# A change to a kernel

A Trainium2 kernel in raw Bass. Each change is traced through the code before it is run; then its result is given, and at the end why.

## The inputs

From the reference program:

~~~python
D_MODEL = 1024
BATCH = 1
SEQ = 256
DEPTH = 2
DEC_BATCH = 8
DEC_SEQ = 16
PAST_LEN = 256
CHUNK = 64
N_A = DEPTH // 2
N_B = DEPTH - N_A
GMLP_BLOCK = 128
D_GATE = 2 * D_MODEL
N_SG = 8
SG_W = D_GATE // N_SG
N_HEADS = 8
NOPE_DIM = 64
ROPE_DIM = 32
V_DIM = 64
Q_RANK = 384
KV_RANK = 256
ROPE_THETA = 10000.0
Q_BLOCK = 128
SCALE = (NOPE_DIM + ROPE_DIM) ** -0.5
N_EGROUPS = 4
EXPERTS_PER_GROUP = 4
N_EXPERTS = N_EGROUPS * EXPERTS_PER_GROUP
TOP_K = 2
D_EXPERT = 512
EPS = 1e-6
NEG = -1e30
kernel_name = 'yoco_gmlp_mla_hmoe_stream_step'
~~~

The reference program's inputs, by name, type and shape:

~~~text
x_prompt: float32 [1, 256, 1024]
x_sample: float32 [8, 16, 1024]
cache_ckv: float32 [8, 256, 256]
cache_krope: float32 [8, 256, 32]
norm_mix: float32 [2, 1024]
norm_ffn: float32 [2, 1024]
gm_w_in: float32 [1, 1024, 4096]
gm_b_in: float32 [1, 4096]
gm_ln_g: float32 [1, 2048]
gm_ln_b: float32 [1, 2048]
gm_w_s: float32 [1, 8, 128, 128]
gm_b_s: float32 [1, 8, 128]
gm_w_out: float32 [1, 2048, 1024]
gm_b_out: float32 [1, 1024]
kv_norm: float32 [1024]
w_dkv: float32 [1024, 288]
kv_a_norm: float32 [256]
k_rope_norm: float32 [32]
w_uk: float32 [256, 8, 64]
w_uv: float32 [256, 8, 64]
k_nope_norm: float32 [64]
w_dq: float32 [1, 1024, 384]
q_a_norm: float32 [1, 384]
w_uq: float32 [1, 384, 8, 96]
q_nope_norm: float32 [1, 64]
q_rope_norm: float32 [1, 32]
w_o: float32 [1, 512, 1024]
moe_w_group: float32 [2, 1024, 4]
moe_b_group: float32 [2, 4]
moe_w_expert: float32 [2, 1024, 16]
moe_b_expert: float32 [2, 16]
moe_w1: float32 [2, 16, 1024, 512]
moe_w3: float32 [2, 16, 1024, 512]
moe_w2: float32 [2, 16, 512, 1024]
~~~

## The kernel

This version passes the check below. Parts that the changes do not touch are left out, as marked.

~~~python
from contextlib import ExitStack
import numpy as np
import concourse.bass as bass
from concourse import mybir
ALU = mybir.AluOpType
ACT = mybir.ActivationFunctionType
AX = mybir.AxisListType
F32 = mybir.dt.float32
F32R = mybir.dt.float32r
I32 = mybir.dt.int32
U32 = mybir.dt.uint32
P = 128
TILES = 3
SAMPLE = 2
TOK = TILES * P
D = 1024
KD = D // P
DG = 2048
# ... lines 19 to 21 left out
SEQ, DECB, DECS, PAST = 256, 8, 16, 256
CHUNK = 64
HEADS, NOPE, ROPE, VD = 8, 64, 32, 64
QK = NOPE + ROPE
QR, KVR = 384, 256
SCALE = QK ** -0.5
# ... lines 28 to 35 left out
CAP = 72
# ... lines 37 to 41 left out
N_IN, N_OUT = 8, 4
V_STORED, LAT_STORED = 16, 16 + 96
M_MOE = [N_IN + N_OUT, N_IN + N_OUT + 3 * NE]
C_ID, C_UP, C_ONE = 0, 128, 256
C_COS, C_SIN = 384, 384 + TILES * 16
C_MASK = C_SIN + TILES * 16
C_RANKW = C_MASK + 128
C_IOTA = C_RANKW + 16
C_HEADS = C_IOTA + 16
C_OWN = C_HEADS + 224
C_EPS = C_OWN + 240
C_SLOT = C_EPS + 1
CONST_W = C_SLOT + CAP
# ... lines 55 to 76 left out
def build(nc, A, O):
    top = ExitStack()
    with top:
        def sem(name):
            return top.enter_context(nc.semaphore(name))
        def sb(name, shape, dt=F32, scope=top):
            return scope.enter_context(nc.sbuf_tensor(name, shape, dt))
# ... lines 84 to 86 left out
        const = sb("const", [P, CONST_W])
        ident, upper, ones = const[:, C_ID:C_ID + P], const[:, C_UP:C_UP + P], const[:, C_ONE:C_ONE + P]
# ... lines 89 to 96 left out
        ps = top.enter_context(nc.psum_tensor("ps", [P, 8, 512], F32))
# ... lines 98 to 101 left out
        def dve_link(v, ins):
            steps["dve"] += 1
            ins.then_inc(dve_step, 1)
            v.wait_ge(dve_step, steps["dve"])
# ... lines 106 to 133 left out
        def split_product(pe, m, outs, xh, xl, wh, wl, nk, halves, start=True, stop=True):
# ... lines 135 to 181 left out
        v_mean, v_square, v_ready, h_mixed = map(sem, ["v_mean", "v_square", "v_ready", "h_mixed"])
# ... lines 183 to 199 left out
        def gm_sync(sp):
# ... lines 201 to 208 left out
            for m in range(1, N_IN + N_OUT):
                if m >= 2:
                    sp.wait_ge(w_used, m - 1)
                src = in_weights(m) if m < N_IN else out_weights(m - N_IN)
# ... lines 213 to 356 left out
        def gm_scalar(a):
            a.wait_ge(ws_zeroed, 1)
            for t in range(TILES):
                a.wait_ge(ld_h[t], 16)
                act_link(a, nc.scalar.activation(squares[:, 0:D], h[:, t], ACT.Square, accum_out=stat[:, 0, t:t + 1]))
                nc.scalar.activation(stat[:, 1, t:t + 1], stat[:, 0, t:t + 1], ACT.Sqrt, bias=gmst[:, 19:20],
                                     scale=1.0 / D).then_inc(rms_ready, 1)
# ... lines 364 to 369 left out
            for m in range(N_V):
# ... lines 371 to 375 left out
                if m == 3:
                    a.wait_ge(v_mean, 1)
                    for t in range(TILES):
                        nc.scalar.activation(squares, vv[:, t], ACT.Square, bias=gmst[:, 12 + t:13 + t],
                                             accum_out=gmst[:, 15 + t:16 + t]).then_inc(v_square, 1)
                        a.wait_ge(v_square, t + 1)
                    nc.scalar.activation(gmst[:, 15:18], gmst[:, 15:18], ACT.Sqrt, bias=gmst[:, 19:20],
                                         scale=1.0 / DG).then_inc(rms_ready, 1)
# ... lines 384 to 584 left out
        both = sb("rt_both", [P, 2, TILES, NE], F32, moe)
# ... lines 586 to 599 left out
        moe.close()
        xT_rows = [rows[:, 3], spare[:, 0], rows[:, 3]]
        y_rows = [rows[:, i] for i in range(4)] + [spare[:, i] for i in range(2)]
        BX, BA, BB, BH, BY, BR = 0, 2, 3, 4, 5, 7
        pad_written = sem("pad_written")
        rt_xn, rt_xT, rt_xTc, rt_logits = sem("rt_xn"), sem("rt_xT"), sem("rt_xTc"), sem("rt_logits")
        rt_exp, rt_picked, rt_rank = sem("rt_expd"), sem("rt_pickd"), sem("rt_rankd")
        rt_hot = sem("rt_hotd")
# ... lines 608 to 615 left out
        def at_least(eng, s, n):
            if not isinstance(n, int) or n > 0:
                eng.wait_ge(s, n)
# ... lines 619 to 730 left out
        def first_max(v, x, n, out, value, key):
            shape = [P, TILES, n]
# ... lines 733 to 747 left out
        def route_vector(v, l):
# ... lines 749 to 781 left out
            shape = [P, TILES, NE]
# ... lines 783 to 800 left out
        def expert_hot(v, e):
            shape = [P, TILES, CAP]
            nc.vector.tensor_tensor(hot[:, e], const[:, C_SLOT:C_SLOT + CAP].unsqueeze(1).to_broadcast(shape),
                                    spot[:, :, e].unsqueeze(2).to_broadcast(shape), ALU.is_equal).then_inc(rt_hot, 1)
# ... lines 805 to 828 left out
        def route_scalar(a, l):
            def square(t):
                a.wait_ge(h_mixed, TILES * l + t + 1)
                act_link(a, nc.scalar.activation(squares_junk[:], h[:, t], ACT.Square, accum_out=stat[:, 0, t:t + 1]))
            def xT_copy(t):
                n = TILES * l + t
                a.wait_ge(rt_xT, n + 1)
                if t == 2:
                    a.wait_ge(rt_logits, n - 1)
                nc.scalar.activation(xT_rows[t].rearrange("p (b n) -> p b n", b=2), ps[:, 2 * t:2 * t + 2], ACT.Copy
                                     ).then_inc(rt_xTc, 1)
            square(0)
            square(1)
            xT_copy(0)
# ... lines 843 to 845 left out
            nc.scalar.activation(stat[:, 1, 0:TILES], stat[:, 0, 0:TILES], ACT.Sqrt, bias=const[:, C_EPS:C_EPS + 1],
                                 scale=1.0 / D).then_inc(rms_ready, 1)
# ... lines 848 to 851 left out
            nc.scalar.activation(ex[:], ex[:], ACT.Exp).then_inc(rt_exp, 1)
        def route_tensor(pe, l):
            if l == 0:
                pe.wait_ge(ld_route, 16 * 8)
            def transpose_rows(t):
                pe.wait_ge(rt_xn, TILES * l + t + 1)
                for k in range(KD):
                    last = nc.tensor.transpose(ps[:, 2 * t + k // 4, (k % 4) * P:(k % 4 + 1) * P],
                                               rows[:, t, k * P:(k + 1) * P], ident)
                last.then_inc(rt_xT, 1)
            def logits(t):
                pe.wait_ge(rt_xTc, TILES * l + t + 1)
                for k in range(KD):
                    last = nc.tensor.matmul(ps[:, BR, 32 * t:32 * t + NT], xT_rows[t][:, k * P:(k + 1) * P],
# ... lines 866 to 886 left out
        def moe_split_h(a, l, j, hi, r, q):
# ... lines 888 to 893 left out
            nc.scalar.activation(w_hi[hi][:], w_raw[slot], ACT.Copy).then_inc(wh_ready, 1)
        def moe_split_l(v, l, j, hi, r):
            slot = SLOT[l][r]
            v.wait_ge(wh_ready, M_MOE[l] + j + 2)
            nc.vector.tensor_tensor(w_lo[slot], w_raw[slot], w_hi[hi][:].bitcast(F32), ALU.subtract).then_inc(wl_ready, 1)
# ... lines 899 to 902 left out
        def moe_scalar(a, l):
            E0 = NE * l
            def x_high(e, par):
                a.wait_ge(xT_done, E0 + e + 1)
                nc.scalar.activation(x_part(xsplit[par][0]), x_banks(), ACT.Copy).then_inc(xh_ready, 1)
# ... lines 908 to 911 left out
            def y_copy(e, par):
# ... lines 913 to 916 left out
                nc.scalar.activation(rows[0:CAP, 2 + par].rearrange("p (b n) -> p b n", b=2), ps[0:CAP, BY:BY + 2],
                                     ACT.Copy).then_inc(y_out, 1)
            def store_y(e, par):
# ... lines 920 to 922 left out
                a.dma_start(yrows[bass.ds(row, CAP), :], rows[0:CAP, 2 + par, :]).then_inc(y_stored, 16)
            x_high(0, 0)
            def step(e, par, m):
                a.wait_ge(w_used, M_MOE[l] + (1 if is_first(e) else 3 * e))
                at_least(a, hid_done, E0 + e)
                nc.scalar.activation(sil[:], ps[0:CAP, BA], ACT.Silu).then_inc(silu_done, 1)
                if not is_first(e):
                    hidden_high(e - 1)
                moe_split_h(a, l, *([3, 0, 3, 0] if is_first(e) else [3 * e + 2, 2, 5 if par else 2, m]))
                if is_last(e):
                    y_copy(e - 1, 1 - par)
                    store_y(e - 1, 1 - par)
                    return
                x_high(e + 1, 1 - par)
                if is_first(e):
                    moe_split_h(a, l, 4, 1, 4, 0)
                else:
                    moe_split_h(a, l, 3 * e + 3, 0, 0 if par else 3, m + par)
                    y_copy(e - 1, 1 - par)
                    moe_split_h(a, l, 3 * e + 4, 1, 1 if par else 4, m + par)
                    store_y(e - 1, 1 - par)
# ... lines 944 to 963 left out
        def moe_vector(v, l):
# ... lines 965 to 978 left out
            def step(e, par, m):
                if not is_first(e):
                    hidden_low(e - 1)
                moe_split_l(v, l, *([3, 0, 3] if is_first(e) else [3 * e + 2, 2, 5 if par else 2]))
                v.wait_ge(w_used, M_MOE[l] + (2 if is_first(e) else 3 * e + 1))
                v.wait_ge(silu_done, E0 + e + 1)
                nc.vector.tensor_tensor(hid[:].rearrange("q (k p) -> q k p", k=KE), by_slice(sil[:], KE), by_slice(ps[0:CAP, BB], KE),
                                        ALU.mult).then_inc(hid_done, 1)
                if is_last(e):
                    return
                x_low(e + 1, 1 - par)
                if is_first(e):
                    moe_split_l(v, l, 4, 1, 4)
                else:
                    moe_split_l(v, l, 3 * e + 3, 0, 0 if par else 3)
                    moe_split_l(v, l, 3 * e + 4, 1, 1 if par else 4)
# ... lines 995 to 1010 left out
        def moe_tensor(pe, l):
# ... lines 1012 to 1047 left out
            def step(e, par, m):
                f = is_first(e)
                pe.wait_ge(xl_ready, E0 + e + 1)
                at_least(pe, silu_done, E0 + e)
                product_x(e, par, *([0, 0, 0] if f else [3 * e - 1, 2, 2 if par else 5]), BA).then_inc(w_used, 1)
                if not f:
                    transpose_hidden(e - 1)
                at_least(pe, hid_done, E0 + e)
                product_x(e, par, *([1, 1, 1] if f else [3 * e, 0, 3 if par else 0]), BB).then_inc(w_used, 1)
                if f:
                    gather_x(1)
                elif not is_last(e):
                    transpose_x(e + 1, 1 - par)
                if not f:
                    product_y(e - 1, 3 * e + 1, 1, 4 if par else 1)
# ... lines 1063 to 1068 left out
            with pe.Fori(0, EXTRA) as i:
                with pe.If(n_over > i):
# ... lines 1071 to 1092 left out
                                                    moe_w_view(raw[:, 2], KE)[:, k, c * 512:c * 512 + 512],
                                                    start=k == 0, stop=k == KE - 1)
# ... lines 1095 to 1106 stand in the diff
        wukT = pcT[0:QK].rearrange("p s h b q -> p (s h b q)").rearrange("p (h n) -> p h n", h=HEADS)
        gain2 = sb("at_gain", [P, D], F32, at)
        work = sb("at_work", [P, 4, D], F32, at)
        oT = sb("at_oT", [P, 4, TOK], F32, at)
        c_sb = sb("at_c", [P, TILES, KVR + ROPE], F32, at)
        q_sb = sb("at_q", [P, TILES, HEADS, QK], F32, at)
# ... lines 1113 to 1118 left out
        qT = sb("at_qT", [QK, 2, HEADS, P], F32, at)
        qTs = gain2[0:QK].rearrange("p (b n) -> p b n", b=DECB)
        cqT = sb("at_cqT", [P, 3, P], F32, at)
        kst = sb("at_kstat", [P, 2, HEADS], F32, at)
        kcat = sb("at_kcat", [P, 2, HEADS, QK], F32, at)
        cq_sb = kcat[:].rearrange("p a h n -> p (a h n)")[:, 0:TILES * QR].rearrange("p (t n) -> p t n", t=TILES)
        kTp = raw[0:QK, 1, 0:HEADS * SEQ].rearrange("p (h k) -> p h k", h=HEADS)
        vp = raw[:, 1, HEADS * SEQ:HEADS * SEQ + 2 * HEADS * VD].rearrange("p (t n) -> p t n", t=2)
# ... lines 1127 to 1140 stand in the diff
        uq_end = QR // P * HEADS * QK
        w_uq = raw[:, 2, 0:uq_end].rearrange("p (k n) -> p k n", k=QR // P)
# ... lines 1143 to 1148 left out
        uk_T, uk_Tc, ch_T, ch_c, ch_K, ch_sq, ch_ssq, ch_rms, ch_rinv = map(
            sem, ["uk_T", "uk_Tc", "ch_T", "ch_cd", "ch_K", "ch_sqd", "ch_ssq", "ch_rmsd", "ch_rinvd"])
# ... lines 1151 to 1158 stand in the diff
            sem, ["at_lat", "at_cqn", "at_cqTd", "at_cqTc", "at_qd", "at_qc"])
        at_qn, at_qT, at_qTc = sem("at_qn"), sem("at_qTd"), sem("at_qTc")
        at_T, at_cTc, at_kv, at_sq, at_red, at_ms, at_rt = map(
            sem, ["at_T", "at_cTc", "at_kv", "at_sqd", "at_red", "at_ms", "at_rt"])
        at_v, at_kcat, at_KT, at_kT = sem("at_v"), sem("at_kcatd"), sem("at_KT"), sem("at_kTd")
        at_sc, at_p1, at_e, at_p2, at_PTc, at_pv, at_o = map(
# ... lines 1165 to 1176 stand in the diff
                         ).then_inc(ld_cache[half], 16)
            sp.dma_start(cst[:, n, KVR:], A["cache_krope"].rearrange("b (t p) r -> p (b t) r", p=P)[:, n]
# ... lines 1179 to 1194 left out
        def at_pool(g):
# ... lines 1196 to 1201 left out
            g.dma_start(g_qk[0:NOPE, 0:1], A["q_nope_norm"][0].rearrange("(n a) -> n a", a=1),
                        allow_slow_non_contiguous=True).then_inc(ld_atg, 16)
# ... lines 1204 to 1209 stand in the diff
            g.dma_start(O[4].rearrange("b s r -> (b s) r"), c_sb[:, SAMPLE, 0:KVR]).then_inc(stored, 16)
            g.dma_start(O[5].rearrange("b s r -> (b s) r"), kr[:, SAMPLE, :]).then_inc(stored, 16)
        def mean_square_rows(v, x, a, b, st):
            n, w = x.shape[1], b - a
# ... lines 1214 to 1217 left out
        def scale_rows(v, x, a, b, st, gain_row=None):
            y = x[:, :, a:b]
            shape = [P, x.shape[1], b - a]
# ... lines 1221 to 1239 left out
        def at_vector(v):
            inverse_rms(v, work[:, 0])
            v.wait_ge(ld_kvg, 32)
            for t in range(TILES):
                if t:
                    v.wait_ge(at_xT, 2 * t)
                norm_rows(t, work[:, 0]).then_inc(at_xn, 1)
# ... lines 1247 to 1251 left out
            nc.vector.memset(krT[0:NOPE], 0.0).then_inc(pads_zeroed, 1)
            nc.vector.memset(wukT[NOPE:QK], 0.0).then_inc(pads_zeroed, 1)
# ... lines 1254 to 1268 left out
            nc.vector.tensor_copy(c_sb[:, SAMPLE, KVR:], kr[:, SAMPLE]).then_inc(at_lat, 1)
# ... lines 1270 to 1285 left out
            shape = [P, TILES, HEADS, 16]
            qr_ = q_sb[:, :, :, NOPE:QK]
            tmpq = work[:, 0, 0:TILES * HEADS * ROPE].rearrange("p (t h c) -> p t h c", t=TILES, h=HEADS)
            rotate(v, qr_, tmpq, cos3.unsqueeze(2).to_broadcast(shape), sin3.unsqueeze(2).to_broadcast(shape), shape)
# ... lines 1290 to 1305 stand in the diff
            nc.vector.tensor_copy(oT[VD:P, :, SEQ:], o3[VD:P, :, 1]).then_inc(at_o, 1)
            moe_split_l(v, 1, 0, 0, 0)
            moe_split_l(v, 1, 1, 1, 1)
            v.wait_ge(stored, LAT_STORED)
            dve_link(v, nc.vector.memset(picked[:, TILES].bitcast(F32), 0.0))
# ... lines 1311 to 1317 stand in the diff
            nc.vector.tensor_scalar(rinv[:, 4 * half:4 * half + 4, 0:KC], ps[:, 6:8].rearrange("p b (x k) -> p (b x) k", x=2),
                                    1.0 / NOPE, EPS, ALU.mult, ALU.add).then_inc(ch_rms, 1)
        def inverse_key_rms(v, half):
# ... lines 1321 to 1342 stand in the diff
            nc.vector.tensor_reduce(kst[:, n], sq[:].rearrange("p (h d) -> p h d", h=HEADS), AX.X, ALU.add
                                    ).then_inc(at_red, 1)
# ... lines 1345 to 1347 left out
            nc.vector.reciprocal(kst[:, n], kst[:, n]).then_inc(at_rt, 1)
            nc.vector.tensor_copy(kcat[:, n, :, NOPE:], kr[:, n].unsqueeze(1).to_broadcast([P, HEADS, ROPE])
                                  ).then_inc(at_kcat, 1)
# ... lines 1351 to 1391 stand in the diff
                                 ps[0:NOPE, 0:4].rearrange("p b n -> p (b n)"), ACT.Copy).then_inc(uk_Tc, 1)
            def cache_copies(b):
                a.wait_ge(ch_T, b + 1)
                nc.scalar.activation(cTs[:, bass.ds(b, 1)].rearrange("p a s k -> p (a s k)"), ps[:, 0], ACT.Copy
                                     ).then_inc(ch_c, 1)
                nc.scalar.activation(krT[NOPE:QK, bass.ds(b, 1)].rearrange("p a k -> p (a k)"), ps[NOPE:QK, 1, 0:KC],
                                     ACT.Copy).then_inc(ch_c, 1)
# ... lines 1399 to 1411 left out
            for t in range(TILES):
                if t == 1:
                    roots_of_keys(a, 0)
                for i in range(2):
# ... lines 1416 to 1418 left out
                    nc.scalar.activation(work[:, 2 + i].rearrange("p (b n) -> p b n", b=2), ps[:, 2 * i:2 * i + 2],
                                         ACT.Copy).then_inc(at_xc, 1)
                a.wait_ge(at_proj, t + 1)
                nc.scalar.activation(c_sb[:, t], ps[:, 4, 0:KVR + ROPE], ACT.Copy).then_inc(at_projc, 1)
                nc.scalar.activation(cq_sb[:, t], ps[:, 5, 0:QR], ACT.Copy).then_inc(at_projc, 1)
# ... lines 1424 to 1428 left out
            for t in range(TILES):
# ... lines 1430 to 1432 left out
                nc.scalar.activation(cqT[:], ps[:, 6, 0:QR].rearrange("p (k t) -> p k t", k=3), ACT.Copy).then_inc(at_cqTc, 1)
# ... lines 1434 to 1439 left out
            nc.scalar.activation(cTn[:].rearrange("p s k -> p (s k)"), ps[:, 6, 0:2 * P], ACT.Copy).then_inc(nw_copy, 1)
# ... lines 1441 to 1449 stand in the diff
                else:
                    nc.scalar.activation(qTs.rearrange("p b (h q) -> p h b q", h=HEADS),
                                         src.rearrange("p (h b q) -> p h b q", h=HEADS, b=DECB), ACT.Copy,
# ... lines 1453 to 1482 stand in the diff
        at_PTx = sem("at_PTx")
        def roots_of_keys(a, half):
# ... lines 1485 to 1493 stand in the diff
                nc.scalar.activation(cT[:, n], ps[:, 0, 0:KVR].rearrange("p (k t) -> p k t", k=2), ACT.Copy
                                     ).then_inc(at_cTc, 1)
            def kT_copy(n):
                a.wait_ge(at_KT, n + 1)
                nc.scalar.activation(kTp[:, :, n * P:(n + 1) * P].rearrange("p (b h) n -> p b h n", b=2),
                                     ps[0:QK, 4:6].rearrange("p b (h n) -> p b h n", h=4), ACT.Copy,
                                     scale=g_qk[:, 1:2]).then_inc(at_kT, 1)
            c_copy(0)
            for n in range(NEW):
# ... lines 1503 to 1505 left out
                nc.scalar.activation(vp[:, n], ps[:, 3], ACT.Copy).then_inc(at_v, 1)
# ... lines 1507 to 1513 left out
        def at_tensor(pe):
# ... lines 1515 to 1538 left out
            def prepare(b, par):
# ... lines 1540 to 1545 left out
                for hp in range(4):
                    if hp % 2 == 0 and b:
                        pe.wait_ge(ch_sq, 2 * b + hp // 2 - 1)
# ... lines 1549 to 1604 left out
            nc.tensor.transpose(ps[0:QK, 6, 2 * P:3 * P], c_sb[:, SAMPLE, KVR - NOPE:], ident).then_inc(nw_product, 1)
            pe.wait_ge(nw_copy, 2)
            pe.wait_ge(at_v, NEW)
# ... lines 1608 to 1613 left out
            for hp in range(4):
# ... lines 1615 to 1636 stand in the diff
                        last = nc.tensor.matmul(ps[:, 2 * s + hh // 4, (hh % 4) * P:(hh % 4 + 1) * P],
# ... lines 1638 to 1693 stand in the diff
                    last = nc.tensor.matmul(ps[:, hh // 4, (hh % 4) * P:(hh % 4 + 1) * P],
                                            w_uv[:, s, (hh // 2) * P:(hh // 2 + 1) * P],
# ... lines 1696 to 1706 stand in the diff
            def turn(n):
                at_least(pe, at_cTc, n)
# ... lines 1709 to 1782 left out
def kernel(**inputs):
# ... lines 1784 to 1789 left out
    for name in _INS:
        a = _np.ascontiguousarray(inputs[name])
        arrays[f"in_{name}_dram"] = a
        ins[name] = nc.dram_tensor(f"in_{name}_dram", a.shape, _mybir.dt.from_np(a.dtype), kind="ExternalInput").ap()
    arrays["in_const_dram"] = constants()
    ins["const"] = nc.dram_tensor("in_const_dram", (P, CONST_W), _mybir.dt.float32, kind="ExternalInput").ap()
    for i, (shape, dtype) in enumerate(_OUTS):
# ... lines 1797 to 1801 left out
~~~

## The check

Each version is built for the chip and then run in the instruction-level simulator with its race detector on. The run must end, and the outputs must be finite and agree with the reference within bounds. A version can fail by a data race, a semaphore race, a deadlock, NaN or inf, wrong values, a read of memory that it has not written, or a refusal by the build. The simulator fills memory that was never written with NaN and refuses most reads of bytes that still belong to an earlier tile.

## Change 1, to the kernel above

~~~diff
--- before.py
+++ after.py
@@ -1095,12 +1095,14 @@
                     last.then_inc(s["pe"], 1)
         at = ExitStack()
         KC = 2 * P
-        KALL = KC + P
+        KALL = KC + DECS
+        UNITS = [(0, 0, HEADS), (1, 0, HEADS // 2), (1, HEADS // 2, HEADS)]
         cst = sb("at_cache", [P, 2 * DECB, KVR + ROPE], F32, at)
         cTs = sb("at_cache_cT", [P, DECB, 2, KC], F32, at)
         w_uk = sb("at_w_uk", [P, 2, HEADS * NOPE], F32, at)
         krT = sb("at_krT", [QK, DECB + 1, KC], F32, at)
-        rinv = sb("at_rinv", [P, DECB, KALL], F32, at)
+        rinv = sb("at_rinv", [P, DECB, KC], F32, at)
+        psT = sb("at_psT", [P, 2, 4 * P], F32, at)
         qa = sb("at_qa", [P, 2, DECB, HEADS * DECS], F32, at)
         sqT = qa[:].rearrange("p s b n -> p s (b n)")
         pcT = sb("at_pcT", [P, 2, HEADS, DECB, DECS], F32, at)
@@ -1127,14 +1129,13 @@
         new_rinv = sb("at_new_rinv", [P, P], F32, at)
         cTn = sb("at_cTn", [P, 2, P], F32, at)
         q_words = q_sb[:].rearrange("p t h n -> p (t h n)")
-        s_sb = q_words[:, 0:2 * KALL].rearrange("p (a k) -> p a k", a=2)
-        psT = q_words[:, 2 * KALL:4 * KALL].rearrange("p (a k) -> p a k", a=2)
-        sst = sb("at_sample_stat", [P, 2, 3], F32, at)
+        s_sb = q_words[:, 0:DECB * KALL].rearrange("p (b k) -> p b k", b=DECB)
+        sst = sb("at_sample_stat", [P, DECB, 3], F32, at)
         rmax = sb("at_rmax", [P, HEADS], F32, at)
         rsum = sb("at_rsum", [P, HEADS], F32, at)
         at.close()
-        p_sb = work[:, 0:2].rearrange("p a n -> p (a n)")
-        pT = work[:, 2:4].rearrange("p a n -> p (a n)")
+        p_sb, pT = work[:, 0], work[:, 1]
+        c_own = work[0:DECS, 2:4].rearrange("k a n -> k (a n)").rearrange("k (b r) -> k b r", b=DECB)
         w_dkv = raw[:, 0, 0:KD * (KVR + ROPE)].rearrange("p (k n) -> p k n", k=KD)
         w_dq = raw[:, 1, 0:KD * QR].rearrange("p (k n) -> p k n", k=KD)
         w_uv = raw[:, 1, KD * QR:].rearrange("p (k n) -> p k n", k=2)
@@ -1151,8 +1152,9 @@
         nw_product, nw_copy, nw_ssq, nw_rinv, sq_ready = map(
             sem, ["nw_product", "nw_copy", "nw_ssq", "nw_rinvd", "sq_readyd"])
         qa_done, qa_copied = sem("qa_done"), sem("qa_copied")
-        sm_s, sm_step, sm_max, sm_exp, sm_rsum, sm_p, sm_pT, sm_pTc, sm_pc, sm_pcc = map(
-            sem, ["sm_s", "sm_step", "sm_maxd", "sm_expd", "sm_rsum", "sm_p", "sm_pT", "sm_pTc", "sm_pc", "sm_pcc"])
+        sm_s, sm_max, sm_exp, sm_p, sm_pT, sm_pTc, sm_pc, sm_pcc = map(
+            sem, ["sm_s", "sm_maxd", "sm_expd", "sm_p", "sm_pT", "sm_pTc", "sm_pc", "sm_pcc"])
+        sm_new, ld_own = sem("sm_new"), sem("ld_own")
         sm_o, pads_zeroed = sem("sm_o"), sem("pads_zeroed")
         at_xn, at_xT, at_xc, at_proj, at_projc = map(sem, ["at_xn", "at_xTd", "at_xc", "at_proj", "at_projc"])
         at_lat, at_cqn, at_cqT, at_cqTc, at_qd, at_qc = map(
@@ -1165,12 +1167,7 @@
             sem, ["at_sc", "at_p1", "at_e", "at_p2", "at_PTc", "at_pv", "at_o"])
         at_y = sem("at_y")
         NEW = 2
-        def pairs_of(eng, step, n):
-            step(0, 0)
-            with eng.Fori(0, n // 2 - 1) as i:
-                step(2 * i + 1, 1)
-                step(2 * i + 2, 0)
-            step(n - 1, 1)
+        O_BANK, Q_ORDER = [2, 4, 0], [SAMPLE, 0, 1]
         def load_cached(sp, half):
             n = slice(8 * half, 8 * half + 8)
             sp.dma_start(cst[:, n, 0:KVR], A["cache_ckv"].rearrange("b (t p) r -> p (b t) r", p=P)[:, n]
@@ -1204,6 +1201,8 @@
             g.dma_start(g_qk[0:NOPE, 1:2], A["k_nope_norm"].rearrange("(n a) -> n a", a=1),
                         allow_slow_non_contiguous=True).then_inc(ld_atg, 16)
             g.wait_ge(at_lat, 1)
+            for b in range(DECB):
+                g.dma_start(c_own[:, b], c_sb[b * DECS:(b + 1) * DECS, SAMPLE, 0:KVR]).then_inc(ld_own, 16)
             for t in range(2):
                 g.dma_start(O[2][0, t * P:(t + 1) * P, :], c_sb[:, t, 0:KVR]).then_inc(stored, 16)
                 g.dma_start(O[3][0, t * P:(t + 1) * P, :], kr[:, t, :]).then_inc(stored, 16)
@@ -1290,16 +1289,30 @@
             nc.vector.tensor_copy(qr_, tmpq).then_inc(at_qn, 1)
             v.wait_ge(nw_ssq, 1)
             nc.vector.tensor_scalar(new_rinv[:], ps[:, 7, 0:P], 1.0 / NOPE, EPS, ALU.mult, ALU.add).then_inc(nw_rinv, 1)
-            for t in range(2):
-                prompt_softmax(v, t)
-            def step(b, par):
+            unit_scores(v, 0)
+            unit_softmax(v, 0)
+            v.wait_ge(sq_ready, 1)
+            dve_link(v, nc.vector.reciprocal(new_rinv[:], new_rinv[:]))
+            v.wait_ge(sm_new, 1)
+            s_new = s_sb[:, :, KC:]
+            new = ps[:, 5, 0:2 * P].rearrange("p (a b k) -> p a b k", a=2, b=DECB)
+            dve_link(v, nc.vector.tensor_tensor(s_new, new[:, 0], new_rinv[:].rearrange("p (b k) -> p b k", b=DECB), ALU.mult))
+            dve_link(v, nc.vector.tensor_tensor(s_new, s_new, new[:, 1], ALU.add))
+            scores(v, 0)
+            unit_out(v, 0)
+            for b in range(DECB):
+                if b + 1 < DECB:
+                    scores(v, b + 1)
                 v.wait_ge(sm_exp, b + 1)
-                nc.vector.reciprocal(sst[:, par, 2:3], sst[:, par, 2:3]).then_inc(sm_rsum, 1)
-                v.wait_ge(sm_rsum, b + 1)
-                nc.vector.tensor_scalar(s_sb[:, par], s_sb[:, par], sst[:, par, 2:3], None, ALU.mult).then_inc(sm_p, 1)
-                if not (isinstance(b, int) and b == DECB - 1):
-                    scores(v, b + 1, 1 - par)
-            pairs_of(v, step, DECB)
+                dve_link(v, nc.vector.reciprocal(sst[:, b, 2:3], sst[:, b, 2:3]))
+                nc.vector.tensor_scalar(s_sb[:, b], s_sb[:, b], sst[:, b, 2:3], None, ALU.mult).then_inc(sm_p, 1)
+                if b in (1, 5):
+                    unit_scores(v, b // 4 + 1)
+                if b in (2, 6):
+                    unit_softmax(v, b // 4 + 1)
+                if b == 4:
+                    unit_out(v, 1)
+            unit_out(v, 2)
             v.wait_ge(sm_o, 1)
             o3 = ps[:, 0:2].rearrange("p b (h x q) -> p (b h) x q", h=2, x=2)
             nc.vector.tensor_copy(oT[0:VD, :, SEQ:], o3[0:VD, :, 0]).then_inc(at_o, 1)
@@ -1311,7 +1324,7 @@
             for t in range(TILES):
                 v.wait_ge(at_y, t + 1)
                 nc.vector.tensor_tensor(h[:, t].rearrange("p (c n) -> p c n", c=2), h[:, t].rearrange("p (c n) -> p c n", c=2),
-                                        ps[:, 2 * t:2 * t + 2], ALU.add).then_inc(h_mixed, 1)
+                                        ps[:, O_BANK[t]:O_BANK[t] + 2], ALU.add).then_inc(h_mixed, 1)
                 weigh_rows(v, 1, t)
         def mean_squares(v, half):
             v.wait_ge(ch_ssq, 4 * half + 4)
@@ -1321,22 +1334,13 @@
             v.wait_ge(ch_rinv, half + 1)
             x = rinv[:, 4 * half:4 * half + 4, 0:KC]
             dve_link(v, nc.vector.reciprocal(x, x))
-        def scores(v, b, par):
+        def scores(v, b):
             v.wait_ge(sm_s, b + 1)
-            if not (isinstance(b, int) and b < 2):
-                v.wait_ge(sm_pT, b - 1)
-            x = s_sb[:, par]
-            nc.vector.tensor_tensor(x, ps[:, par, 0:KALL], rinv[:, bass.ds(b, 1)].rearrange("p a k -> p (a k)"), ALU.mult
-                                    ).then_inc(sm_step, 1)
-            v.wait_ge(sm_step, 4 * b + 1)
-            nc.vector.tensor_tensor(x, x, ps[:, 2 + par, 0:KALL], ALU.add).then_inc(sm_step, 1)
-            v.wait_ge(sm_step, 4 * b + 2)
-            own = const[:, bass.ds(C_OWN + P - DECS - DECS * b, P)]
-            nc.vector.tensor_tensor(x[:, KC:], x[:, KC:], own, ALU.add).then_inc(sm_step, 1)
-            v.wait_ge(sm_step, 4 * b + 3)
-            nc.vector.tensor_reduce(sst[:, par, 0:1], x, AX.X, ALU.max).then_inc(sm_step, 1)
-            v.wait_ge(sm_step, 4 * b + 4)
-            nc.vector.tensor_scalar(sst[:, par, 1:2], sst[:, par, 0:1], -SCALE, None, ALU.mult).then_inc(sm_max, 1)
+            x = s_sb[:, b, 0:KC]
+            dve_link(v, nc.vector.tensor_tensor(x, ps[:, b % 2, 0:KC], rinv[:, b], ALU.mult))
+            dve_link(v, nc.vector.tensor_tensor(x, x, ps[:, b % 2, KC:2 * KC], ALU.add))
+            dve_link(v, nc.vector.tensor_reduce(sst[:, b, 0:1], s_sb[:, b], AX.X, ALU.max))
+            nc.vector.tensor_scalar(sst[:, b, 1:2], sst[:, b, 0:1], -SCALE, None, ALU.mult).then_inc(sm_max, 1)
         def key_rows(v, n):
             k3 = ps[:, 1 + n].rearrange("p (h d) -> p h d", h=HEADS)
             v.wait_ge(at_sq, n + 1)
@@ -1351,41 +1355,45 @@
             v.wait_ge(at_rt, 2 * n + 2)
             nc.vector.tensor_tensor(kcat[:, n, :, 0:NOPE], k3, kst[:, n].unsqueeze(2).to_broadcast([P, HEADS, NOPE]),
                                     ALU.mult).then_inc(at_kcat, 1)
-        def softmax(v, t, x, shape):
-            m, s = rmax[:], rsum[:]
-            dve_link(v, nc.vector.tensor_reduce(m, x, AX.X, ALU.max))
-            nc.vector.tensor_tensor(x, x, m.unsqueeze(2).to_broadcast(shape), ALU.subtract).then_inc(at_p1, 1)
-            v.wait_ge(at_e, t + 1)
-            dve_link(v, nc.vector.tensor_reduce(s, x, AX.X, ALU.add))
-            dve_link(v, nc.vector.reciprocal(s, s))
-            nc.vector.tensor_tensor(x, x, s.unsqueeze(2).to_broadcast(shape), ALU.mult).then_inc(at_p2, 1)
         at_ps = sem("at_ps")
-        def prompt_softmax(v, t):
-            nk = (t + 1) * P
-            p3 = p_sb.rearrange("p (h k) -> p h k", h=HEADS)
-            s3 = ps[:, 0:4].rearrange("p b (h k) -> p (b h) k", h=2)
-            v.wait_ge(at_sc, t + 1)
-            if t:
-                v.wait_ge(at_PTx, t)
+        def unit_view(u, x):
+            t, h0, h1 = UNITS[u]
+            return x.rearrange("p (h k) -> p h k", h=h1 - h0)
+        def unit_scores(v, u):
+            t, h0, h1 = UNITS[u]
+            n = h1 - h0
+            x, m = unit_view(u, p_sb), rmax[:, 0:n]
+            s3 = ps[:, 6:8].rearrange("p b (h k) -> p (b h) k", h=n // 2)
+            v.wait_ge(at_sc, u + 1)
+            if u:
+                v.wait_ge(at_PTx, u)
             else:
                 v.wait_ge(at_qT, TILES)
             if t:
-                nc.vector.tensor_scalar(p3[:, :, 0:P], s3[:, :, 0:P], SCALE, None, ALU.mult).then_inc(at_ps, 1)
+                nc.vector.tensor_scalar(x[:, :, 0:P], s3[:, :, 0:P], SCALE, None, ALU.mult).then_inc(at_ps, 1)
             own = slice(t * P, (t + 1) * P)
-            nc.vector.scalar_tensor_tensor(p3[:, :, own], s3[:, :, own], SCALE,
-                                           const[:, C_MASK:C_MASK + P].unsqueeze(1).to_broadcast([P, HEADS, P]),
+            nc.vector.scalar_tensor_tensor(x[:, :, own], s3[:, :, own], SCALE,
+                                           const[:, C_MASK:C_MASK + P].unsqueeze(1).to_broadcast([P, n, P]),
                                            ALU.mult, ALU.add).then_inc(at_ps, 1)
-            v.wait_ge(at_ps, [1, 3][t])
-            softmax(v, t, p3[:, :, 0:nk], [P, HEADS, nk])
-            if t:
-                v.wait_ge(sq_ready, 1)
-                dve_link(v, nc.vector.reciprocal(new_rinv[:], new_rinv[:]))
-                dve_link(v, nc.vector.tensor_copy(rinv[:, :, KC:], new_rinv[:].unsqueeze(1).to_broadcast([P, DECB, P])))
-                scores(v, 0, 0)
-            v.wait_ge(at_pv, t + 1)
-            o3 = ps[:, 6:8].rearrange("p b (h x q) -> p (b h) x q", h=2, x=2)
-            nc.vector.tensor_copy(oT[0:VD, :, t * P:(t + 1) * P], o3[0:VD, :, 0]).then_inc(at_o, 1)
-            nc.vector.tensor_copy(oT[VD:P, :, t * P:(t + 1) * P], o3[VD:P, :, 1]).then_inc(at_o, 1)
+            v.wait_ge(at_ps, 2 * u + 1)
+            dve_link(v, nc.vector.tensor_reduce(m, x, AX.X, ALU.max))
+            nc.vector.tensor_tensor(x, x, m.unsqueeze(2).to_broadcast([P, n, (t + 1) * P]), ALU.subtract).then_inc(at_p1, 1)
+        def unit_softmax(v, u):
+            t, h0, h1 = UNITS[u]
+            n = h1 - h0
+            x, s = unit_view(u, p_sb), rsum[:, 0:n]
+            v.wait_ge(at_e, u + 1)
+            dve_link(v, nc.vector.tensor_reduce(s, x, AX.X, ALU.add))
+            dve_link(v, nc.vector.reciprocal(s, s))
+            nc.vector.tensor_tensor(x, x, s.unsqueeze(2).to_broadcast([P, n, (t + 1) * P]), ALU.mult).then_inc(at_p2, 1)
+        def unit_out(v, u):
+            t, h0, h1 = UNITS[u]
+            nb = 1 if t else 2
+            o3 = ps[:, 6:6 + nb].rearrange("p b (h x q) -> p (b h) x q", h=2, x=2)
+            pair = slice(h0 // 2, h1 // 2)
+            v.wait_ge(at_pv, u + 1)
+            nc.vector.tensor_copy(oT[0:VD, pair, t * P:(t + 1) * P], o3[0:VD, :, 0]).then_inc(at_o, 1)
+            nc.vector.tensor_copy(oT[VD:P, pair, t * P:(t + 1) * P], o3[VD:P, :, 1]).then_inc(at_o, 1)
         def at_scalar(a):
             a.wait_ge(uk_T, 1)
             nc.scalar.activation(wukT[0:NOPE].rearrange("p h n -> p (h n)"),
@@ -1441,9 +1449,9 @@
             nc.scalar.activation(krT[NOPE:QK, DECB, 0:P], ps[NOPE:QK, 6, 2 * P:3 * P], ACT.Copy).then_inc(nw_copy, 1)
             a.wait_ge(nw_product, 2)
             nc.scalar.activation(sqT[:, 0, 0:512], ps[:, 3], ACT.Square).then_inc(nw_copy, 1)
-            for t in range(TILES):
-                a.wait_ge(at_qT, t + 1)
-                src = ps[0:QK, 0:2].rearrange("p c n -> p (c n)")
+            for i, t in enumerate(Q_ORDER):
+                a.wait_ge(at_qT, i + 1)
+                src = ps[0:QK, 2 * i:2 * i + 2].rearrange("p c n -> p (c n)")
                 if t < SAMPLE:
                     nc.scalar.activation(qT[:, t].rearrange("p h n -> p (h n)"), src, ACT.Copy,
                                          scale=g_qk[:, 0:1]).then_inc(at_qTc, 1)
@@ -1453,30 +1461,41 @@
                                          scale=g_qk[:, 2:3]).then_inc(at_qTc, 1)
             a.wait_ge(nw_rinv, 1)
             nc.scalar.activation(new_rinv[:], new_rinv[:], ACT.Sqrt).then_inc(sq_ready, 1)
-            for t in range(2):
-                n = (t + 1) * P
-                probabilities(a, t, p_sb.rearrange("p (h k) -> p h k", h=HEADS)[:, :, 0:n])
-                if t == 0:
-                    a.wait_ge(qa_done, 1)
-                    for s in range(2):
-                        nc.scalar.activation(qa[:, s].rearrange("p b (h q) -> p h b q", h=HEADS),
-                                             ps[:, 2 * s:2 * s + 2].rearrange("p c (h b q) -> p (c h) b q", h=4, b=DECB),
-                                             ACT.Copy).then_inc(qa_copied, 1)
-                for c in range(t + 1):
-                    a.wait_ge(at_PTx, [0, 1][t] + c + 1)
-                    nc.scalar.activation(pT[:, c * D:(c + 1) * D].rearrange("p (b n) -> p b n", b=2),
-                                         ps[:, 4 + 2 * c:6 + 2 * c], ACT.Copy).then_inc(at_PTc, 1)
-            def step(b, par):
+            def probabilities(u):
+                a.wait_ge(at_p1, u + 1)
+                nc.scalar.activation(p_sb, p_sb, ACT.Exp).then_inc(at_e, 1)
+            def turned(u):
+                a.wait_ge(at_PTx, u + 1)
+                nc.scalar.activation(pT.rearrange("p (b n) -> p b n", b=2), ps[:, 6:8], ACT.Copy).then_inc(at_PTc, 1)
+            def sample_exp(b):
                 a.wait_ge(sm_max, b + 1)
-                nc.scalar.activation(s_sb[:, par], s_sb[:, par], ACT.Exp, bias=sst[:, par, 1:2], scale=SCALE,
-                                     accum_out=sst[:, par, 2:3]).then_inc(sm_exp, 1)
+                nc.scalar.activation(s_sb[:, b], s_sb[:, b], ACT.Exp, bias=sst[:, b, 1:2], scale=SCALE,
+                                     accum_out=sst[:, b, 2:3]).then_inc(sm_exp, 1)
+            def sample_latent(b):
+                a.wait_ge(sm_pc, b + 1)
+                nc.scalar.activation(pcT[:, :, :, b, :], ps[:, 4 + b % 2, 0:2 * P].rearrange("p (s h q) -> p s h q", s=2, h=HEADS),
+                                     ACT.Copy).then_inc(sm_pcc, 1)
+            probabilities(0)
+            a.wait_ge(qa_done, 1)
+            for s in range(2):
+                nc.scalar.activation(qa[:, s].rearrange("p b (h q) -> p h b q", h=HEADS),
+                                     ps[:, 2 * s:2 * s + 2].rearrange("p c (h b q) -> p (c h) b q", h=4, b=DECB),
+                                     ACT.Copy).then_inc(qa_copied, 1)
+            turned(0)
+            sample_exp(0)
+            for b in range(DECB):
+                if b + 1 < DECB:
+                    sample_exp(b + 1)
                 a.wait_ge(sm_pT, b + 1)
-                nc.scalar.activation(psT[:, par], ps[:, 4 + par, 0:KALL], ACT.Copy).then_inc(sm_pTc, 1)
-                a.wait_ge(sm_pc, b + 1)
-                nc.scalar.activation(pcT[:, :, :, bass.ds(b, 1), :].rearrange("p s h a q -> p s h (a q)"),
-                                     ps[:, 6 + par, 0:2 * P].rearrange("p (s h q) -> p s h q", s=2, h=HEADS),
-                                     ACT.Copy).then_inc(sm_pcc, 1)
-            pairs_of(a, step, DECB)
+                nc.scalar.activation(psT[:, b % 2, 0:KC], ps[:, 2 + b % 2, 0:KC], ACT.Copy).then_inc(sm_pTc, 1)
+                nc.scalar.activation(psT[0:DECS, b % 2, KC:KC + P], ps[0:DECS, 2 + b % 2, KC:KC + P], ACT.Copy).then_inc(sm_pTc, 1)
+                if b in (3, 7):
+                    turned(b // 4 + 1)
+                if b:
+                    sample_latent(b - 1)
+                if b in (1, 5):
+                    probabilities(b // 4 + 1)
+            sample_latent(DECB - 1)
             a.wait_ge(sm_o, 1)
             moe_split_h(a, 1, 0, 0, 0, 0)
             moe_split_h(a, 1, 1, 1, 1, 0)
@@ -1485,9 +1504,6 @@
             a.wait_ge(ch_rms, half + 1)
             x = rinv[:, 4 * half:4 * half + 4, 0:KC]
             nc.scalar.activation(x, x, ACT.Sqrt).then_inc(ch_rinv, 1)
-        def probabilities(a, t, x):
-            a.wait_ge(at_p1, t + 1)
-            nc.scalar.activation(x, x, ACT.Exp).then_inc(at_e, 1)
         def key_tiles(a):
             def c_copy(n):
                 a.wait_ge(at_T, n + 1)
@@ -1615,22 +1631,25 @@
                 last = nc.tensor.matmul(ps[:, 7, 0:P], head_sums(hp), sqT[:, 0, hp * P:(hp + 1) * P], start=hp == 0, stop=hp == 3)
             last.then_inc(nw_ssq, 1)
             pe.wait_ge(at_qn, 1)
-            for t in range(TILES):
-                at_least(pe, at_qTc, t)
+            pe.wait_ge(at_kT, NEW)
+            for i, t in enumerate(Q_ORDER):
                 for hh in range(HEADS):
-                    last = nc.tensor.transpose(ps[0:QK, hh // 4, (hh % 4) * P:(hh % 4 + 1) * P], q_sb[:, t, hh], ident)
+                    last = nc.tensor.transpose(ps[0:QK, 2 * i + hh // 4, (hh % 4) * P:(hh % 4 + 1) * P], q_sb[:, t, hh], ident)
                 last.then_inc(at_qT, 1)
-            pe.wait_ge(at_qTc, TILES)
-            pe.wait_ge(at_kT, NEW)
-            def sample_scores(b, par):
+            def sample_scores(b):
                 if b >= 2:
                     pe.wait_ge(sm_max, b - 1)
-                for cols, keys in ((slice(0, KC), cTs[:, b]), (slice(KC, KALL), cTn)):
+                for s in range(2):
+                    nc.tensor.matmul(ps[:, b % 2, 0:KC], qa[:, s, b], cTs[:, b, s], start=s == 0, stop=s == 1)
+                nc.tensor.matmul(ps[:, b % 2, KC:2 * KC], qTs[:, b], krT[:, b], start=True, stop=True).then_inc(sm_s, 1)
+            def new_scores():
+                for b in range(DECB):
+                    own = slice(b * DECS, (b + 1) * DECS)
                     for s in range(2):
-                        nc.tensor.matmul(ps[:, par, cols], qa[:, s, b], keys[:, s], start=s == 0, stop=s == 1)
-                nc.tensor.matmul(ps[:, 2 + par, 0:KC], qTs[:, b], krT[:, b],
-                                 start=True, stop=True)
-                nc.tensor.matmul(ps[:, 2 + par, KC:KALL], qTs[:, b], krT[:, DECB, 0:P], start=True, stop=True).then_inc(sm_s, 1)
+                        nc.tensor.matmul(ps[:, 5, own], qa[:, s, b], cTn[:, s, own], start=s == 0, stop=s == 1)
+                    last = nc.tensor.matmul(ps[:, 5, P + b * DECS:P + (b + 1) * DECS], qTs[:, b], krT[:, DECB, own],
+                                            start=True, stop=True)
+                last.then_inc(sm_new, 1)
             def latent_queries():
                 for hh in range(HEADS):
                     for s in range(2):
@@ -1638,56 +1657,73 @@
                                                 wukT[:, hh, s * P:(s + 1) * P], qTs[:, :, hh * DECS:(hh + 1) * DECS],
                                                 start=True, stop=True)
                 last.then_inc(qa_done, 1)
+            def unit_products(u):
+                t, h0, h1 = UNITS[u]
+                n = (t + 1) * P
+                if u:
+                    pe.wait_ge(at_o, 2 * u)
+                for i, hh in enumerate(range(h0, h1)):
+                    last = nc.tensor.matmul(ps[:, 6 + i * n // 512, i * n % 512:i * n % 512 + n], qT[:, t, hh], kTp[:, hh, 0:n],
+                                            start=True, stop=True)
+                last.then_inc(at_sc, 1)
+            def unit_turn(u):
+                t, h0, h1 = UNITS[u]
+                x = unit_view(u, p_sb)
+                pe.wait_ge(at_p2, u + 1)
+                i = 0
+                for c in range(t + 1):
+                    for hh in range(h1 - h0):
+                        last = nc.tensor.transpose(ps[:, 6 + i // 4, (i % 4) * P:(i % 4 + 1) * P], x[:, hh, c * P:(c + 1) * P], ident)
+                        i += 1
+                last.then_inc(at_PTx, 1)
+            def unit_values(u):
+                t, h0, h1 = UNITS[u]
+                pe.wait_ge(at_PTc, u + 1)
+                for i in range((h1 - h0) // 2):
+                    hp = h0 // 2 + i
+                    for c in range(t + 1):
+                        last = nc.tensor.matmul(ps[:, 6 + i // 2, (i % 2) * 256:(i % 2) * 256 + 256], vp[:, c, hp * P:(hp + 1) * P],
+                                                pT[:, c * 512 + i * 256:c * 512 + i * 256 + 256], start=c == 0, stop=c == t)
+                last.then_inc(at_pv, 1)
             pe.wait_ge(pads_zeroed, 2)
-            for t in range(2):
-                if t:
-                    pe.wait_ge(qa_copied, 2)
-                for hh in range(HEADS):
-                    last = nc.tensor.matmul(ps[:, hh // 2, (hh % 2) * SEQ:(hh % 2) * SEQ + (t + 1) * P],
-                                            qT[:, t, hh], kTp[:, hh, 0:(t + 1) * P], start=True, stop=True)
-                last.then_inc(at_sc, 1)
-                pe.wait_ge(at_ps, [1, 3][t])
-                if t == 0:
-                    latent_queries()
-                else:
-                    sample_scores(0, 0)
-                    sample_scores(1, 1)
-                pe.wait_ge(at_p2, t + 1)
-                for c in range(t + 1):
-                    if t and c == 0:
-                        pe.wait_ge(at_PTc, 1)
-                    if c:
-                        pe.wait_ge(at_o, 2)
-                    for hh in range(HEADS):
-                        last = nc.tensor.transpose(ps[:, 4 + 2 * c + hh // 4, (hh % 4) * P:(hh % 4 + 1) * P],
-                                                   p_sb[:, hh * SEQ + c * P:hh * SEQ + (c + 1) * P], ident)
-                    last.then_inc(at_PTx, 1)
-                pe.wait_ge(at_PTc, [1, 3][t])
-                for hp in range(HEADS // 2):
-                    for c in range(t + 1):
-                        last = nc.tensor.matmul(ps[:, 6 + hp // 2, (hp % 2) * 256:(hp % 2) * 256 + 256],
-                                                vp[:, c, hp * P:(hp + 1) * P],
-                                                pT[:, c * D + hp * 256:c * D + hp * 256 + 256], start=c == 0, stop=c == t)
-                last.then_inc(at_pv, 1)
-            pe.wait_ge(at_o, 4)
-            def step(b, par):
-                if 0 < b < DECB - 1:
-                    sample_scores(b + 1, 1 - par)
+            pe.wait_ge(nw_rinv, 1)
+            pe.wait_ge(at_qTc, 2)
+            unit_products(0)
+            latent_queries()
+            pe.wait_ge(at_qTc, TILES)
+            unit_turn(0)
+            pe.wait_ge(qa_copied, 2)
+            new_scores()
+            sample_scores(0)
+            unit_values(0)
+            sample_scores(1)
+            pe.wait_ge(ld_own, 16 * DECB)
+            for b in range(DECB):
+                if b >= 2:
+                    pe.wait_ge(sm_pTc, 2 * b - 2)
                 pe.wait_ge(sm_p, b + 1)
-                for c in range(3):
-                    last = nc.tensor.transpose(ps[:, 4 + par, c * P:(c + 1) * P], s_sb[:, par, c * P:(c + 1) * P], ident)
-                last.then_inc(sm_pT, 1)
+                for c in range(2):
+                    nc.tensor.transpose(ps[:, 2 + b % 2, c * P:(c + 1) * P], s_sb[:, b, c * P:(c + 1) * P], ident)
+                nc.tensor.transpose(ps[0:DECS, 2 + b % 2, KC:KC + P], s_sb[:, b, KC:KALL], ident).then_inc(sm_pT, 1)
+                if b in (3, 7):
+                    unit_turn(b // 4 + 1)
+                if b == 4:
+                    unit_values(1)
+                if b + 2 < DECB:
+                    sample_scores(b + 2)
                 if b >= 2:
                     pe.wait_ge(sm_pcc, b - 1)
-                pe.wait_ge(sm_pTc, b + 1)
+                pe.wait_ge(sm_pTc, 2 * b + 2)
                 for s in range(2):
                     for c in range(3):
-                        rows_ = c_sb[:, SAMPLE] if c == 2 else cst[:, 2 * b + c]
-                        last = nc.tensor.matmul(ps[:, 6 + par, s * P:(s + 1) * P], rows_[:, s * P:(s + 1) * P],
-                                                psT[:, par, c * P:(c + 1) * P], start=c == 0, stop=c == 2)
+                        rows_ = c_own[:, b] if c == 2 else cst[:, 2 * b + c]
+                        probs = psT[0:DECS if c == 2 else P, b % 2, c * P:(c + 1) * P]
+                        last = nc.tensor.matmul(ps[:, 4 + b % 2, s * P:(s + 1) * P], rows_[:, s * P:(s + 1) * P], probs,
+                                                start=c == 0, stop=c == 2)
                 last.then_inc(sm_pc, 1)
-            for b in range(DECB):
-                step(b, b % 2)
+                if b in (0, 4):
+                    unit_products(b // 4 + 1)
+            unit_values(2)
             pe.wait_ge(sm_pcc, DECB)
             for hh in range(HEADS):
                 for s in range(2):
@@ -1696,11 +1732,11 @@
                                             pcT[:, s, hh].rearrange("p b q -> p (b q)"), start=s == 0, stop=s == 1)
             last.then_inc(sm_o, 1)
             pe.wait_ge(ld_wo, 16)
-            pe.wait_ge(at_o, 6)
-            for t in range(TILES):
+            for t in range(TILES):
+                pe.wait_ge(at_o, [2, 6, 8][t])
                 for c in range(2):
                     for k in range(4):
-                        last = nc.tensor.matmul(ps[:, 2 * t + c], oT[:, k, t * P:(t + 1) * P],
+                        last = nc.tensor.matmul(ps[:, O_BANK[t] + c], oT[:, k, t * P:(t + 1) * P],
                                                 w_o[:, k, c * 512:c * 512 + 512], start=k == 0, stop=k == 3)
                 last.then_inc(at_y, 1)
         def expand(pe):
~~~

### Trace

1. The hunks in order.
   - Buffers: `KALL` becomes 272, and `UNITS` names three prompt units. `rinv` loses its new-key columns and `psT` becomes its own buffer. `s_sb` holds 8 rows of 272 in `q_words`, and `sst` grows. `p_sb`/`pT` are `work[:, 0]`/`work[:, 1]`, and `c_own` lies on `work[0:16, 2:4]`.
   - Semaphores: `sm_step` and `sm_rsum` go, `sm_new` and `ld_own` arrive. `O_BANK = [2, 4, 0]`, `Q_ORDER = [2, 0, 1]`.
   - Pool: 8 DMAs fill `c_own`.
   - Vector: the prompt units are interleaved with the samples, and the residual add reads `ps[:, O_BANK[t]:O_BANK[t] + 2]`.
   - Scalar: query copies come from banks 2i and 2i+1. Copies cover the units (banks 6, 7), probabilities (2, 3) and latents (4, 5).
   - Tensor: the same split. The output projection goes to `O_BANK[t] + c` with `at_o` waits of 2, 6, 8.

2. Space. `rinv` drops 8·128·4 = 4096 B and `psT` adds 2·512·4 = 4096 B. `sst` grows from 24 to 96 B. Growth is 72 B before padding. `s_sb` needs 8·272 = 2176 of the 2304 words of `q_words`. `c_own` needs 8·256 = 2048 words, exactly `work[:, 2:4]`. The shapes fit.

3. Who writes `c_own` before its read? Pool waits `at_lat` 1, then issues 8 DMAs adding 128 to `ld_own`. Tensor does `pe.wait_ge(ld_own, 16 * DECB)` = 128. The Trainium skill (DMA: Bandwidth & Descriptors) says only the full count means that the data has landed, and the full sum is awaited. The earlier tenants of `work[:, 2:4]` are the projection inputs, consumed before `c_sb` was copied. Scratch use in left-out lines 1270 to 1285 cannot be judged.

4. Query transposes: can they overwrite live banks? i = 0, 1, 2 use banks 0-1, 2-3, 4-5. Bank 4-5 key copies are ended by the moved `pe.wait_ge(at_kT, NEW)`. `at_qTc` 2 covers the sample queries and prompt tile 0, which `latent_queries` (banks 0 to 3) and `unit_products(0)` need. `at_qTc` 3 precedes `new_scores` in bank 5. Bank 7's old reader is ended by `nw_rinv` 1.

5. Units. u = 0 has 8 heads of 128 columns, filling banks 6 and 7. u = 1 has 4 heads of 256, also 1024 columns. `at_ps` reaches 1, 3, 5 against `2 * u + 1`. For u = 1 the turned columns are c·512 + hh·128, and the values read c·512 + i·256, which match. The value product fills bank 6 only, in two groups, each complete before the next starts. `at_o` is 2 before `unit_products(1)` and 4 before `unit_products(2)`, so banks 6 and 7 were read.

6. New keys. `new_scores` writes columns 16b and 128 + 16b of bank 5; Vector splits them as (a b k) and fills all of `s_new` before the first reduce. The removed `own` addition masked other samples' keys, now never formed. Whether it also masked inside the 16 keys depends on `constants()`, which is left out.

7. Sample loop, b = 0: `scores(1)` waits `sm_s` 2, issued before the loop. Scalar reaches `sm_exp` 1, Tensor transposes into bank 2, two copies bring `sm_pTc` to 2, and the wait is 2. b = 4: reuse of bank 2 waits `sm_pTc` 6, which is samples 0 to 3 copied, at least what is needed. Bank 4 waits `sm_pcc` 3. b = 7: the last wait is `sm_pTc` 16, and 8·2 = 16 are made. `psT[:, b % 2]` is rewritten only after transpose b, which follows product b-2 in Tensor order. The [128, 16] transpose lands on 16 partitions, and only those are copied and read.

8. Is there a cycle? `unit_scores(1)` on Vector at b = 1 needs `at_sc` 2, made at Tensor's b = 0 end, needing `at_o` 2, made before the Vector loop. Scalar's `probabilities(1)` at b = 1 follows it, and `unit_softmax(1)` at b = 2 gets `at_e` 2. Unit 2 repeats this at 5, 6, 7; `unit_values(2)` precedes the final `unit_out(2)`. Every wait has an earlier producer.

9. Output projection. Tile 0 goes to banks 2-3, whose copies are done by `sm_pTc` 16. Tile 1 goes to banks 4-5, covered by `sm_pcc` 8. Tile 2 goes to banks 0-1, covered by `at_o` 8, after Vector copied the sample outputs. The writes are safe on entry.

10. Who next writes banks 0-1, holding tile 2's product? Layer 1 routing: `transpose_rows(0)` waits `rt_xn, TILES * l + t + 1` = 4 and writes `ps[:, 2 * t + k // 4, ...]`, banks 0 and 1. Vector reads those banks only at t = 2 of its `at_y` loop, after `weigh_rows(v, 1, 0)` and `weigh_rows(v, 1, 1)`. Before the change tile t sat in banks 2t, the banks that `transpose_rows(t)` overwrites, so a signal following add t protected them. Now tile 2's read is protected only if `rt_xn` 4 comes after add 2.

11. When does `rt_xn` reach 4? The body of `weigh_rows` is left out. `route_scalar` runs `square(0)`, `square(1)`, `xT_copy(0)`, then, after three left-out lines, the Sqrt over `stat[:, 0, 0:TILES]`. `xT_copy(0)` waits on the transposes of tile 0, hence `rt_xn` 4. So the rows signalled for tile 0 cannot depend on the normalising root, which comes later on the same engine. That fits gain-weighted rows signalled per tile, and `weigh_rows(v, 1, t)` stands directly behind each `h_mixed` increment. Under that reading, `rt_xn` 4 fires after add 0.

12. Timeline: Tensor finishes all three tiles (`at_y` 3) and may start `transpose_rows(0)` into banks 0-1 while Vector is at add 1. Vector's `v.wait_ge(at_y, 3)` orders its read after the projection, but no printed wait orders the transposes after that read. The skill (PSUM — Partial Sum Buffer) makes two engines on one bank and quadrant an error, and tile 2's residual could also be overwritten. `transpose_rows(1)` into 2-3 and `transpose_rows(2)` into 4-5 follow reads already made.

13. Weighing. The unit and sample pipelines close on their counts, and no deadlock, space or legality fault appears. The remaining fault is structural: `O_BANK[2] = 0` against routing's tile 0 banks. It rests on `rt_xn` being raised inside `weigh_rows`, which Scalar's order strongly supports. The forecast is a data race on PSUM banks 0 and 1, Tensor transposes against Vector's add of tile 2.

Verdict before the run: it fails with a data race (chance of passing: 24 in 100).

### Result

The version failed with a data race.

~~~text
PsumBankConflict: PSUM bank conflict (core 0): DVE READ(ps) and the earlier PE WRITE(ps) both use PSUM bank 0, partitions 0-31, and nothing orders them: the earlier instruction is PE instruction #3118 and engine DVE is only synchronized with PE instructions through #3114.
Prior Instruction I-5623 :  PE Matmult out=[dt.float32@ps_set+384:[[4096, 128], [1, 128]]] in=[dt.float32@const_set:[[1177, 128], [1, 128]], dt.float32@moe_rows_set+384:[[4096, 128], [1, 128]]] start_tensor_calc=True stop_tensor_calc=True is_transpose=True tile_size=(128, 128) tile_position=(0, 0) 
Current Instruction I-2628 : DVE TensorTensor wait:S[at_y]>=3 out=[dt.float32@h_set+2048:[[3072, 128], [1, 1024]]] in=[dt.float32@h_set+2048:[[3072, 128], [1, 1024]], dt.float32@ps_set:[[4096, 128], [1, 1024]]] op=AluOpType.add  update:S[h_mixed]++1
~~~

## Trying a fix

Steps 10 to 12 found it: the DVE add waiting `S[at_y]>=3` (I-2628) reads bank 0, where PE transpose I-5623, #3118, writes; DVE is synchronized only through #3114. `O_BANK` must keep each add ahead of its banks' next writer; `[6, 2, 4]` does.

~~~diff
--- before.py
+++ after.py
@@ -1168,5 +1168,5 @@
         at_y = sem("at_y")
         NEW = 2
-        O_BANK, Q_ORDER = [2, 4, 0], [SAMPLE, 0, 1]
+        O_BANK, Q_ORDER = [6, 2, 4], [SAMPLE, 0, 1]
         def load_cached(sp, half):
             n = slice(8 * half, 8 * half + 8)
@@ -1734,5 +1734,5 @@
             pe.wait_ge(ld_wo, 16)
             for t in range(TILES):
-                pe.wait_ge(at_o, [2, 6, 8][t])
+                pe.wait_ge(at_o, [6, 6, 8][t])
                 for c in range(2):
                     for k in range(4):
~~~

Tile 0 enters banks 6-7 after `at_o` 6 and `at_PTc` 3; adds 1 and 2 precede the routing transposes into 2-3 and 4-5. Routing's bank 7 follows `rt_xn` 4, likely after add 0. Banks 0-1 were read by `at_o` 8. No space or new semaphore is needed. The open risk is wrong values, if the dropped `own` addition also masked inside the 16 new keys. Chance of passing: 80 in 100.

The patched version passed the check.

The run confirms that `O_BANK` [6, 2, 4] with `at_o` waits of 6, 6, 8 passes; it was not run on a chip. The patch cures the fault: each add likely precedes its banks' next writer. That adds 1 and 2 do rests on left-out increments of `rt_xn`, a guess stated as fact. Tile 0's projection gives up its chance to start before `at_o` 6. The 6 was not tested alone. A wait on `h_mixed` before the routing transposes is another place.

## Why change 1 failed

The PSUM page gives the deciding rule: accesses by two engines to one bank and quadrant must be ordered. It gives a hardware error and wrong data for a breach, and the transpose can also replace the projection before it is added. Before the change, add t read banks 2t, those that `transpose_rows(t)` overwrote, so tile t's own signal protected them, if the left-out `weigh_rows` raises `rt_xn` behind each add. A chip could meet this fault; the version was not run on one.

The trace in hindsight. The forecast was right, by the real cause. Steps 10, 11 and 12 decided it, and they hold.

Step 7 is false in "`sm_pTc` 6, which is samples 0 to 3 copied": at two increments per sample, 6 means samples 0 to 2. Reuse of bank 2 at b = 4 needs sample 2, so the check still closes.

Step 11 inferred the left-out `weigh_rows` from Scalar's order; the missing order in the run supports it. Step 6 left the mask inside a sample's 16 keys open, and step 3 the scratch use in left-out lines. The patched version keeps both parts of the change, and its pass in the simulator shows no fault there.

To carry over. When a change moves a tile's result to other PSUM banks, find the next phase's first writer of those banks and check that its wait follows the last read of that tile, since a per-tile signal may have protected only the old pairing of tile and bank.
